# A change to a kernel

A Trainium2 kernel in Tile. Each change is traced through the code before it is run; then its result is given, and at the end why.

## The inputs

From the reference program:

~~~python
D_MODEL = 1024
BATCH = 1
SEQ = 2048
DEPTH = 1
HEAD_DIM = 128
DN_HEADS = D_MODEL // 256
DN_WIDTH = DN_HEADS * HEAD_DIM
CONV_WIDTH = 4
CHUNK = 64
SWA_GROUPS = ((128, 1), (512, 4), (2048, 16))
N_GROUPS = 3
SWA_HEADS = D_MODEL // 256
SWA_WIDTH = SWA_HEADS * HEAD_DIM
ROPE_DIM = HEAD_DIM // 4
ROPE_THETA = 500000.0
N_BRANCHES = 2
EPS = 1e-6
NEG_INF = -1e30
IN_SIZES = (3 * DN_WIDTH, DN_WIDTH, DN_HEADS, DN_HEADS,
            N_GROUPS * SWA_WIDTH, N_GROUPS * SWA_WIDTH, N_GROUPS * SWA_WIDTH, SWA_WIDTH,
            N_BRANCHES * D_MODEL)
IN_COLS = sum(IN_SIZES)
kernel_name = "hybrid_gated_deltanet_dilated_swa_block"
_drawn_inputs = setup_inputs
def setup_inputs(seed: int = 0) -> dict:
    key = jax.random.key(seed)
    ks = jax.random.split(key, 13)
    f32 = jnp.float32
    x = jax.random.normal(ks[0], (BATCH, SEQ, D_MODEL), f32)
    norm_w = 1.0 + 0.02 * jax.random.normal(ks[1], (DEPTH, D_MODEL), f32)
    w_in = jax.random.normal(ks[2], (DEPTH, D_MODEL, IN_COLS), f32) * D_MODEL ** -0.5
    conv_w = jax.random.normal(ks[3], (DEPTH, CONV_WIDTH, 1, 3 * DN_WIDTH), f32) * CONV_WIDTH ** -0.5
    dn_a_log = jnp.log(jax.random.uniform(ks[4], (DEPTH, DN_HEADS), f32, 1.0, 16.0))
    dn_dt_bias = 0.1 * jax.random.normal(ks[5], (DEPTH, DN_HEADS), f32)
    dn_norm_w = 1.0 + 0.02 * jax.random.normal(ks[6], (DEPTH, HEAD_DIM), f32)
    q_norm_w = 1.0 + 0.02 * jax.random.normal(ks[7], (DEPTH, N_GROUPS, HEAD_DIM), f32)
    k_norm_w = 1.0 + 0.02 * jax.random.normal(ks[8], (DEPTH, N_GROUPS, HEAD_DIM), f32)
    w_branch_dn = jax.random.normal(ks[9], (DEPTH, DN_WIDTH, D_MODEL), f32) * DN_WIDTH ** -0.5
    w_branch_swa = jax.random.normal(ks[10], (DEPTH, SWA_WIDTH, D_MODEL), f32) * SWA_WIDTH ** -0.5
    w_out = jax.random.normal(ks[11], (DEPTH, D_MODEL, D_MODEL), f32) * D_MODEL ** -0.5
    return {"x": x, "norm_w": norm_w, "w_in": w_in, "conv_w": conv_w, "dn_a_log": dn_a_log,
            "dn_dt_bias": dn_dt_bias, "dn_norm_w": dn_norm_w, "q_norm_w": q_norm_w, "k_norm_w": k_norm_w,
            "w_branch_dn": w_branch_dn, "w_branch_swa": w_branch_swa, "w_out": w_out}
def setup_inputs(seed=0):
    import zlib
    import numpy as np
    out = dict(_drawn_inputs(seed))
    spreads = {}
    factors = {'norm_w': 5.165,
     'dn_a_log': 3.44,
     'dn_dt_bias': 8.0,
     'dn_norm_w': 8.0,
     'q_norm_w': 8.0,
     'k_norm_w': 8.0}
    for name, (base, spread) in spreads.items():
        noise = np.random.default_rng([zlib.crc32(name.encode()), seed]).standard_normal(out[name].shape)
        drawn = base * np.exp(spread * noise) if base else spread * noise
        out[name] = __import__('jax').numpy.asarray(drawn.astype(out[name].dtype))
    for name, factor in factors.items():
        out[name] = (out[name] * factor).astype(out[name].dtype)
    return out
~~~

## The kernel

This version passes the check below. Parts that the changes do not touch are left out, as marked.

~~~python
import numpy as np
from contextlib import ExitStack
import concourse.bass as bass
from concourse import mybir
F32 = mybir.dt.float32
F32R = mybir.dt.float32r
AF = mybir.ActivationFunctionType
ALU = mybir.AluOpType
PSUM = bass.MemoryType.PSUM
P = 128
T = 2048
D = 1024
KT = D // P
NB = 4
H = 4
G = 3
EPS = 1e-6
NEG = -1e30
SCALE = P ** -0.5
RECW = 704
R_KD, R_KT, R_LO, R_AT, R_QT, R_VS = 0, 128, 256, 320, 448, 576
NIN = 9224
AB_UNIT = (0, 2)
C_DN = 0
C_DNZ = 1536
C_AB = 2048
C_SQ = 2056
C_SK = C_SQ + 1536
C_SV = C_SK + 1536
C_SZ = C_SV + 1536
C_GT = C_SZ + 512
def dr(ap, off, dims):
    return bass.AP(tensor=ap.tensor, offset=ap.offset + off, ap=[list(d) for d in dims])
class Net:
    def __init__(self, ctx, tc, ins, out):
        self.ctx, self.tc, self.nc = ctx, tc, tc.nc
        self.i, self.out = ins, out
    def scratch(self, name, shape):
        return self.tc.dram_tile(shape, F32, name=name)
    def setup(self):
        tc, nc, ctx, i = self.tc, self.nc, self.ctx, self.i
        self.cp = cp = ctx.enter_context(tc.tile_pool(name="const", bufs=1))
        hp = ctx.enter_context(tc.tile_pool(name="hp", bufs=1))
        self.rawp = ctx.enter_context(tc.tile_pool(name="rawp", bufs=3))
        self.ps = ctx.enter_context(tc.tile_pool(name="ps", bufs=2, space=PSUM))
        self.hh = hp.tile([P, NB, KT, 512], F32R, name="hh")
        self.hl = hp.tile([P, NB, KT, 512], F32R, name="hl")
        self.hhf = self.hh.bitcast(F32)
        self.ident = cp.tile([P, P], F32, name="ident")
        self.mhalf = cp.tile([P, 8], F32, name="mhalf")
        nc.vector.memset(self.mhalf, -0.5)
        self.ab = cp.tile([P, 8, 16], F32, name="ab")
# ... lines 53 to 55 left out
        self.gcscr = self.scratch("gcscr", [2 * H * T])
# ... lines 57 to 66 left out
    def split(self, raw, h, l, eng):
        self.nc.scalar.activation(h, raw, AF.Copy)
        eng.tensor_tensor(out=l, in0=raw, in1=h.bitcast(F32), op=ALU.subtract)
    def x_setup(self, xp):
        nc = self.nc
        self.xp = xp
        self.xt, self.xn = {}, {}
        self.x_load(0)
        self.nwb = xp.tile([P, D], F32, name="nwb", bufs=1)
        nc.sync.dma_start(self.nwb, dr(self.i["norm_w"], 0, [[0, P], [1, D]]))
        nc.sync.dma_start(self.ident, self.i["ident"])
        self.x_norm(0)
    def x_load(self, t):
        self.xt[t] = self.xp.tile([P, D], F32, name="xt", bufs=2)
        self.nc.sync.dma_start(self.xt[t], dr(self.i["x"], P * t * D, [[D, P], [1, D]]))
    def x_norm(self, t):
        nc = self.nc
        xt = self.xt.pop(t)
        st = self.xp.tile([P, 2], F32, name="xst", bufs=2)
        xn = self.xn[t] = self.xp.tile([P, D], F32, name="xn", bufs=2)
        nc.scalar.activation(xn, xt, AF.Square, accum_out=st[:, 0:1])
        nc.gpsimd.tensor_scalar(out=st[:, 0:1], in0=st[:, 0:1], scalar1=1.0 / D, scalar2=EPS,
                                op0=ALU.mult, op1=ALU.add)
        nc.gpsimd.tensor_tensor(out=st[:, 1:2], in0=st[:, 0:1], in1=self.mhalf[:, 0:1], op=ALU.pow)
        nc.vector.scalar_tensor_tensor(out=xn, in0=xt, scalar=st[:, 1:2], in1=self.nwb, op0=ALU.mult, op1=ALU.mult)
    def x_trans(self, t):
# ... lines 93 to 95 left out
        for half in range(2):
            pt = self.ps.tile([P, 512], F32, name="mm", bufs=3)
# ... lines 98 to 105 left out
    def swa_setup(self, sp):
        nc, i = self.nc, self.i
        self.sp = sp
        self.mask = sp.tile([P, 384], F32, name="mask", bufs=1)
        self.kq = sp.tile([P, 2, 3, P], F32R, name="kq", bufs=1)
        nc.vector.memset(self.kq[:, :, 0:2, :].bitcast(F32), 0.0)
        self.slot = 0
        self.rope = sp.tile([P, 16, 32], F32, name="rope", bufs=1)
        self.att = []
        self.att_next = 0
    def w384(self, wp, h, g, first=False):
        nc, i = self.nc, self.i
        if h == 0:
            self.wqk = self.sp.tile([P, 2, P], F32, name="wqk", bufs=1)
# ... lines 120 to 122 left out
        wh = wp[0].tile([P, KT, wp[1]], F32R, name="wh")
        wl = wp[0].tile([P, KT, wp[1]], F32R, name="wl")
        yield wh, wl, wqk
        if (h, g) == AB_UNIT:
            raw = self.rawp.tile([P, 4, P], F32, name="raw")[:, 0, 0:KT * 8].rearrange("p (k c) -> p k c", c=8)
            nc.sync.dma_start(raw, dr(i["w_in"], C_AB, [[NIN, P], [P * NIN, KT], [1, 8]]))
            self.split(raw, wh[:, :, 384:], wl[:, :, 384:], nc.gpsimd)
        for k in (0, 4):
            for j, c in enumerate((C_SQ, C_SK, C_SV)):
                raw = self.rawp.tile([P, 4, P], F32, name="raw")
# ... lines 133 to 137 left out
    def s_proj(self, s, ks):
        nc = self.nc
        if s["pr"] is None:
            s["pr"] = self.ps.tile([P, 512], F32, name="mm", bufs=3)
        pr, (wh, wl, _), t = s["pr"], s["w"], s["t"]
        cs = slice((t % 4) * P, (t % 4) * P + P)
        w = 392 if (s["h"], s["g"]) == AB_UNIT else 384
        for k in ks:
            a, b = self.hh[:, t // 4, k, cs], self.hl[:, t // 4, k, cs]
            nc.tensor.matmul(pr[:, :w], a, wh[:, k, :w], start=(k == 0), stop=False)
            nc.tensor.matmul(pr[:, :w], a, wl[:, k, :w], start=False, stop=False)
            nc.tensor.matmul(pr[:, :w], b, wh[:, k, :w], start=False, stop=(k == KT - 1))
    def s_norm(self, s):
        nc, sp, g, t = self.nc, self.sp, s["g"], s["t"]
        pr = s["pr"]
        st = sp.tile([P, 4], F32, name="st", bufs=2)
        if g:
            rec = sp.tile([P, 3, P], F32, name="rec", bufs=2)
            qk, v = rec[:, 0:2, :], rec[:, 2, :]
        else:
            qk = s["qk"] = sp.tile([P, 2, P], F32, name="qk", bufs=3)
            v = s["v"] = sp.tile([P, P], F32, name="v", bufs=6)
# ... lines 160 to 171 left out
        t1 = sp.tile([P, 2, 2, 16], F32, name="t1", bufs=1)
        t2 = sp.tile([P, 2, 2, 16], F32, name="t2", bufs=1)
# ... lines 174 to 183 left out
    def a_load(self, a):
        if a["g"]:
            g, u = a["g"], a["i"]
            off, st = (512 * (u % 4) + u // 4, 4) if g == 1 else (u, 16)
            src = self.rscr[a["h"]][g - 1]
            qk = a["qk"] = self.sp.tile([P, 2, P], F32, name="qk", bufs=3)
            v = a["v"] = self.sp.tile([P, P], F32, name="v", bufs=6)
            self.nc.sync.dma_start(qk.rearrange("p a c -> p (a c)"), dr(src, off * 384, [[st * 384, P], [1, 256]]))
            self.nc.sync.dma_start(v, dr(src, off * 384 + 256, [[st * 384, P], [1, P]]))
        else:
            a["qk"], a["v"] = a["s"]["qk"], a["s"]["v"]
    def a_trans(self, a):
        nc = self.nc
        pt = self.ps.tile([P, 512], F32, name="tp", bufs=2)
        for j in range(2):
            nc.tensor.transpose(pt[:, j * P:(j + 1) * P], a["qk"][:, 1 - j, :], self.ident)
        src = pt[:, :256].rearrange("p (a c) -> p a c", c=P)
        if a["g"] == 2:
            a["kqT"] = self.sp.tile([P, 2, P], F32, name="kqT", bufs=1)
# ... lines 203 to 207 left out
    def a_score(self, a):
        nc, sp, slot = self.nc, self.sp, a["slot"]
        lo, hi = a["span"] = (0, 256) if a["prev"] else (slot * P, slot * P + P)
        sc = self.ps.tile([P, 512], F32, name="sc", bufs=2)
# ... lines 212 to 218 left out
        ol = a["ol"] = sp.tile([P, 130], F32, name="ol", bufs=3)
# ... lines 220 to 223 left out
        p = a["p"] = sp.tile([P, 256], F32, name="p", bufs=2)
        nc.scalar.activation(p[:, lo:hi], sc[:, 256 + lo:256 + hi], AF.Exp, bias=ol[:, 128:129], scale=SCALE,
                             accum_out=ol[:, 129:130])
    def a_ptrans(self, a):
        nc, sp, (lo, hi) = self.nc, self.sp, a["span"]
        pt = self.ps.tile([P, 512], F32, name="tp", bufs=2)
        for c in range(lo, hi, P):
            nc.tensor.transpose(pt[:, c:c + P], a["p"][:, c:c + P], self.ident)
        pT = a["pT"] = sp.tile([P, 256], F32, name="pT", bufs=2)
        nc.scalar.activation(pT[:, lo:hi], pt[:, lo:hi], AF.Copy)
    def a_pv(self, a):
        nc, g, u, slot = self.nc, a["g"], a["i"], a["slot"]
        po = self.ps.tile([P, 512], F32, name="po", bufs=1)
        if a["prev"]:
            nc.tensor.matmul(po[:, :P], a["pT"][:, P - slot * P:256 - slot * P], a["prev"]["v"], start=True, stop=False)
        nc.tensor.matmul(po[:, :P], a["pT"][:, slot * P:slot * P + P], a["v"], start=not a["prev"], stop=True)
        ol = a["ol"]
        nc.vector.tensor_copy(ol[:, :P], po[:, :P])
        row = G * H * 130
        off, st = ((128 * u, 1), (512 * (u % 4) + u // 4, 4), (u, 16))[g]
        nc.sync.dma_start(dr(self.oscr, off * row + (g * H + a["h"]) * 130, [[st * row, P], [1, 130]]), ol)
    def att_add(self, s, step):
        g, h, t = s["g"], s["h"], s["t"]
        if g == 0:
            new = [(t, t > 0, step + 2)]
        elif t < 15:
            return
        else:
            new = [(u, g == 1 and u % 4 > 0, step + 3) for u in range(16)]
        for u, has, ready in new:
            at = max(ready, self.att[-1]["at"] + 1) if self.att else ready
            self.slot = 1 - self.slot
            self.att.append(dict(g=g, h=h, i=u, s=s, at=at, slot=self.slot, prev=self.att[-1] if has else None))
# ... lines 257 to 314 left out
    def att_drain(self):
        while self.att:
            self.att_slots(self.step, 0)
            self.att_slots(self.step, 1)
            self.att_slots(self.step, 2)
            self.step += 1
    def at(self, delay, fn):
        self.ev.append((self.tick + delay, len(self.ev), fn))
    def hook(self):
        self.tick += 1
        while True:
            due = sorted([e for e in self.ev if e[0] <= self.tick], key=lambda e: e[:2])
            if not due:
                return
            self.ev.remove(due[0])
            due[0][2]()
    def att_background(self):
        def go(which):
            if not self.att:
                return
            self.att_slots(self.step, which)
            if which == 2:
                self.step += 1
            self.at(1, lambda: go((which + 1) % 3))
        self.at(1, lambda: go(0))
    def w128(self, c):
        wh = self.wp.tile([P, KT, P], F32R, name="wh1", bufs=2)
        wl = self.wp.tile([P, KT, P], F32R, name="wl1", bufs=2)
        nc = self.nc
        for k in (0, 4):
            raw = self.rawp.tile([P, 4, P], F32, name="raw")
            nc.sync.dma_start(raw, dr(self.i["w_in"], k * P * NIN + c, [[NIN, P], [P * NIN, 4], [1, P]]))
            self.split(raw, wh[:, k:k + 4, :], wl[:, k:k + 4, :], nc.gpsimd)
        return wh, wl
    def cunits(self, units, pre, tail):
        nc = self.nc
        w = self.w128(units[0][0])
        for u, (c, fn) in enumerate(units):
            if u in pre:
                pre[u]()
            wh, wl = w
            for n in range(NB):
                if u + 1 == len(units) and n == 2:
                    tail()
                pr = self.ps.tile([P, 512], F32, name="mm", bufs=3)
                for k in range(KT):
                    a, b = self.hh[:, n, k, :], self.hl[:, n, k, :]
                    nc.tensor.matmul(pr, wh[:, k, :], a, start=(k == 0), stop=False)
                    nc.tensor.matmul(pr, wh[:, k, :], b, start=False, stop=False)
                    nc.tensor.matmul(pr, wl[:, k, :], a, start=False, stop=(k == KT - 1))
                    if k % 2:
                        self.hook()
                fn(n, pr)
                if n == 0 and u + 1 < len(units):
                    w = self.w128(units[u + 1][0])
    def flush(self):
        while self.ev:
            self.hook()
    def dn_setup(self, wp, sm, dp):
        nc, i = self.nc, self.i
        self.wp, self.dp = wp, dp
        self.cw = sm.tile([P, 12, 4], F32, name="cw", bufs=1)
        for j in range(4):
            nc.sync.dma_start(self.cw[:, :, j], dr(i["conv_w"], j * 1536, [[1, P], [P, 12]]))
        self.cmask = sm.tile([P, P], F32, name="cmask", bufs=1)
        nc.sync.dma_start(self.cmask, i["cmask"])
        col = lambda n: sm.tile([P, 64], F32, name=n, bufs=1)
        self.beta, self.ngc, self.nlc, self.egc, self.ek, self.eglb = (
            col(n) for n in ("beta", "ngc", "nlc", "egc", "ek", "eglb"))
        self.nbr, self.ksn, self.vss, self.cq = (col(n) for n in ("nbr", "ksn", "vss", "cq"))
    def ab_math(self):
        nc, i, dp = self.nc, self.i, self.dp
        with self.tc.tile_pool(name="abp", bufs=1) as ap:
            tt = lambda n, w=P: ap.tile([64, w], F32, name=n)
            B, A = tt("B"), tt("A")
            pt = self.ps.tile([P, 512], F32, name="tp", bufs=2)
# ... lines 391 to 397 left out
            V = nc.vector
# ... lines 399 to 402 left out
            nc.scalar.activation(u, y, AF.Abs)
            nc.scalar.activation(u, u, AF.Exp, scale=-1.0)
            V.tensor_scalar(out=s, in0=u, scalar1=2.0, scalar2=None, op0=ALU.add)
            V.reciprocal(s, s)
# ... lines 407 to 420 left out
            V.tensor_copy(s2[:, 1:], gc[:, :P - 1])
            V.tensor_tensor(out=u, in0=gc, in1=s2, op=ALU.subtract)
            V.tensor_tensor(out=e, in0=y, in1=u, op=ALU.subtract)
            V.tensor_tensor(out=u, in0=gc, in1=u, op=ALU.subtract)
            V.tensor_tensor(out=s2, in0=s2, in1=u, op=ALU.subtract)
            V.tensor_tensor(out=e, in0=e, in1=s2, op=ALU.add)
            V.tensor_tensor_scan(out=u, data0=q, data1=e, initial=0.0, op0=ALU.mult, op1=ALU.add)
            nc.sync.dma_start(dr(self.gcscr, 0, [[P, 64], [1, P]]), gc)
            nc.sync.dma_start(dr(self.gcscr, H * T, [[P, 64], [1, P]]), u)
            V.tensor_scalar(out=B, in0=B, scalar1=-80.0, scalar2=None, op0=ALU.max)
            nc.scalar.activation(B, B, AF.Exp, scale=-1.0)
            V.tensor_scalar(out=B, in0=B, scalar1=1.0, scalar2=None, op0=ALU.add)
            V.reciprocal(B, B)
# ... lines 434 to 436 left out
            V.tensor_tensor(out=e1, in0=gc, in1=u, op=ALU.add)
            nc.scalar.activation(e1, e1, AF.Exp)
            V.scalar_tensor_tensor(out=e2, in0=ng, scalar=gc[:, P - 1:P], in1=nl, op0=ALU.add, op1=ALU.add)
            nc.scalar.activation(e2, e2, AF.Exp, bias=u[:, P - 1:P])
            V.tensor_copy(e3, e1[:, 127:128].to_broadcast([64, P]))
            pt = self.ps.tile([P, 512], F32, name="tp", bufs=2)
            id64 = self.ident[:64, :64]
            for j, (src, dst) in enumerate(((B, self.beta), (ng, self.ngc), (e1, self.egc), (e2, self.ek), (nl, self.nlc))):
                nc.tensor.transpose(pt[:, j * 64:(j + 1) * 64], src, id64)
                V.tensor_copy(dst, pt[:, j * 64:(j + 1) * 64])
            nc.tensor.matmul(pt[:, 320:384], e3, id64, start=True, stop=True)
            V.tensor_copy(self.eglb, pt[:, 320:384])
    def conv(self, n, ct, pr, dst):
        nc, dp = self.nc, self.dp
        xr = dp.tile([P, 515], F32, name="xr", bufs=2)
        if n == 0:
            nc.gpsimd.memset(xr[:, 0:3], 0.0)
        else:
            nc.vector.tensor_copy(xr[:, 0:3], self.xr[:, 512:515])
        self.xr = xr
        nc.scalar.activation(xr[:, 3:515], pr, AF.Copy)
        acc = dp.tile([P, 512], F32, name="acc", bufs=2)
        w = self.cw[:, ct, :]
        nc.scalar.activation(acc, pr, AF.Identity, scale=w[:, 3:4])
        for j in (2, 1, 0):
            nc.vector.scalar_tensor_tensor(out=acc, in0=xr[:, j:j + 512], scalar=w[:, j:j + 1], in1=acc,
                                           op0=ALU.mult, op1=ALU.add)
        nc.scalar.activation(dst, acc, AF.Tanh, scale=0.5)
        nc.vector.scalar_tensor_tensor(out=dst, in0=dst, scalar=1.0, in1=acc, op0=ALU.add, op1=ALU.mult)
    def recput(self, n, h, col, width, src, parts=P):
        self.nc.sync.dma_start(dr(self.rec, n * 4 * P * H * RECW + h * RECW + col,
                                  [[H * RECW, parts], [P * H * RECW, 4], [1, width]]), src)
    def k_block(self, h, n, pr):
        nc, dp = self.nc, self.dp
        if n == 0:
            self.kT = dp.tile([P, T], F32, name="kT", bufs=1)
            self.E = dp.tile([P, 16, P], F32, name="E", bufs=1)
        kT, E = self.kT[:, n * 512:(n + 1) * 512], self.E
        self.conv(n, 4 + h, pr, kT)
        self.recput(n, h, R_KT, P, kT.rearrange("p (a c) -> p a c", c=P))
        gcb = dp.tile([P, 2, 4, P], F32, name="gcb", bufs=1)
        nc.sync.dma_start(gcb.rearrange("p a b c -> p a (b c)"),
                          dr(self.gcscr, h * T + n * 512, [[0, P], [H * T, 2], [1, 512]]))
        En = E[:, n * 4:n * 4 + 4, :]
        nc.vector.tensor_tensor(out=gcb[:, 1], in0=gcb[:, 1], in1=self.cmask.unsqueeze(1).to_broadcast([P, 4, P]),
                                op=ALU.add)
        for t in range(4):
            c = h * 16 + n * 4 + t
            nc.vector.scalar_tensor_tensor(out=gcb[:, 0, t], in0=gcb[:, 0, t], scalar=self.ngc[:, c:c + 1],
                                           in1=gcb[:, 1, t], op0=ALU.add, op1=ALU.add)
            nc.scalar.activation(En[:, t, :], gcb[:, 0, t], AF.Exp, bias=self.nlc[:, c:c + 1])
        ss = dp.tile([P, 12], F32, name="ss", bufs=2)
        kd = dp.tile([P, 4, P], F32, name="st4", bufs=2)
        def pe(t0):
            pt = self.ps.tile([P, 512], F32, name="tp", bufs=2)
            for t in (t0, t0 + 1):
                nc.tensor.transpose(pt[:, (t - t0) * P:(t - t0 + 1) * P], kT[:, t * P:(t + 1) * P], self.ident)
            for t in (t0, t0 + 1):
                c = h * 16 + n * 4 + t
                a = pt[:, (t - t0) * P:(t - t0 + 1) * P]
                nc.scalar.activation(kd[:, t, :], a, AF.Square, accum_out=ss[:, t:t + 1])
                nc.scalar.activation(kd[:, t, :], a, AF.Identity, scale=self.ek[:, c:c + 1])
            if t0 == 2:
                fin()
        def fin():
            cs = slice(h * 16 + n * 4, h * 16 + n * 4 + 4)
            self.recput(n, h, R_KD, P, kd)
            G = nc.gpsimd
            G.tensor_scalar(out=ss[:, 0:4], in0=ss[:, 0:4], scalar1=4 * EPS, scalar2=None, op0=ALU.add)
            G.tensor_tensor(out=ss[:, 4:8], in0=ss[:, 0:4], in1=self.mhalf[:, 0:4], op=ALU.pow)
            G.tensor_tensor(out=ss[:, 8:12], in0=ss[:, 4:8], in1=self.beta[:, cs], op=ALU.mult)
            G.tensor_scalar(out=self.vss[:, cs], in0=ss[:, 8:12], scalar1=0.5, scalar2=None, op0=ALU.mult)
            G.tensor_tensor(out=ss[:, 8:12], in0=ss[:, 8:12], in1=ss[:, 4:8], op=ALU.mult)
            G.tensor_scalar(out=self.nbr[:, cs], in0=ss[:, 8:12], scalar1=-1.0, scalar2=None, op0=ALU.mult)
            G.tensor_tensor(out=self.ksn[:, cs], in0=self.nbr[:, cs], in1=self.egc[:, cs], op=ALU.mult)
        self.at(8, lambda: pe(0))
        self.at(9, lambda: pe(2))
    def q_block(self, h, n, pr):
        nc, dp = self.nc, self.dp
        qT = dp.tile([P, 512], F32, name="qT", bufs=2)
        self.conv(n, h, pr, qT)
        self.recput(n, h, R_QT, P, qT.rearrange("p (a c) -> p a c", c=P))
        kT, E = self.kT, self.E
        ss = dp.tile([P, 12], F32, name="ss", bufs=2)
        sq = dp.tile([P, P], F32, name="sq", bufs=1)
        kqh = dp.tile([P, 4, 2, P], F32R, name="kqh", bufs=1)
        kql = dp.tile([P, 4, 2, P], F32R, name="kql", bufs=1)
        la = dp.tile([P, 4, 2, P], F32, name="la", bufs=1)
        kv, qv = (a.rearrange("p (a c) -> p a c", c=P) for a in (kT[:, n * 512:(n + 1) * 512], qT))
        nc.scalar.activation(kqh[:, :, 0, :], kv, AF.Copy)
        nc.gpsimd.tensor_tensor(out=kql[:, :, 0, :], in0=kv, in1=kqh[:, :, 0, :].bitcast(F32), op=ALU.subtract)
        nc.scalar.activation(kqh[:, :, 1, :], qv, AF.Copy)
        nc.vector.tensor_tensor(out=kql[:, :, 1, :], in0=qv, in1=kqh[:, :, 1, :].bitcast(F32), op=ALU.subtract)
        def pe(t0):
            pt = self.ps.tile([P, 512], F32, name="tp", bufs=2)
            pk = self.ps.tile([P, 512], F32, name="sc", bufs=2)
            for t in (t0, t0 + 1):
                b = pk[:, (t - t0) * 256:(t - t0) * 256 + 256]
                rh, rl = (a[:, t].rearrange("p a c -> p (a c)") for a in (kqh, kql))
                nc.tensor.transpose(pt[:, (t - t0) * P:(t - t0 + 1) * P], qT[:, t * P:(t + 1) * P], self.ident)
                nc.tensor.matmul(b, kqh[:, t, 0, :], rh, start=True, stop=False)
                nc.tensor.matmul(b, kqh[:, t, 0, :], rl, start=False, stop=False)
                nc.tensor.matmul(b, kql[:, t, 0, :], rh, start=False, stop=True)
            for t in (t0, t0 + 1):
                nc.scalar.activation(sq, pt[:, (t - t0) * P:(t - t0 + 1) * P], AF.Square, accum_out=ss[:, t:t + 1])
            nc.vector.tensor_tensor(out=la[:, t0:t0 + 2], in0=pk.rearrange("p (a b c) -> p a b c", b=2, c=P),
                                    in1=E[:, n * 4 + t0:n * 4 + t0 + 2, :].unsqueeze(2).to_broadcast([P, 2, 2, P]),
                                    op=ALU.mult)
            if t0 == 2:
                cs = slice(h * 16 + n * 4, h * 16 + n * 4 + 4)
                lt = la[:, :, 0, :]
                self.recput(n, h, R_AT, P, la[:, :, 1, :])
                self.recput(n, h, R_LO, 64, lt[0:64, :, 64:128], 64)
                for s in (0, 1):
                    nc.sync.dma_start(dr(self.lscr, ((h * 16 + n * 4) * 2 + s) * 4096, [[64, 64], [8192, 4], [1, 64]]),
                                      lt[s * 64:(s + 1) * 64, :, s * 64:(s + 1) * 64])
                G = nc.gpsimd
                G.tensor_scalar(out=ss[:, 0:4], in0=ss[:, 0:4], scalar1=4 * EPS, scalar2=None, op0=ALU.add)
                G.tensor_tensor(out=ss[:, 4:8], in0=ss[:, 0:4], in1=self.mhalf[:, 0:4], op=ALU.pow)
                G.tensor_scalar(out=self.cq[:, cs], in0=ss[:, 4:8], scalar1=SCALE, scalar2=None, op0=ALU.mult)
        self.at(8, lambda: pe(0))
        self.at(9, lambda: pe(2))
    def v_block(self, h, n, pr):
        nc, dp = self.nc, self.dp
        vT = dp.tile([P, 512], F32, name="qT", bufs=2)
        self.conv(n, 8 + h, pr, vT)
        vs = dp.tile([P, 4, P], F32, name="st4", bufs=2)
        def pe():
            pt = self.ps.tile([P, 512], F32, name="tp", bufs=2)
            for t in range(4):
                nc.tensor.transpose(pt[:, t * P:(t + 1) * P], vT[:, t * P:(t + 1) * P], self.ident)
            for t in range(4):
                c = h * 16 + n * 4 + t
                nc.scalar.activation(vs[:, t, :], pt[:, t * P:(t + 1) * P], AF.Identity, scale=self.vss[:, c:c + 1])
            self.recput(n, h, R_VS, P, vs)
        self.at(8, pe)
    def nb_out(self):
        nc = self.nc
        pt = self.ps.tile([P, 512], F32, name="tp", bufs=2)
        nc.tensor.transpose(pt[:64, :P], self.nbr, self.ident)
        t = self.dp.tile([64, P], F32, name="nbt", bufs=1)
        nc.vector.tensor_copy(t, pt[:64, :P])
        nc.sync.dma_start(dr(self.nbscr, 0, [[P, 64], [1, P]]), t)
    def inverse(self, ip, done):
        nc = self.nc
        M = ip.tile([P, 64, 64], F32, name="M", bufs=1)
        Z = ip.tile([P, 4096], F32, name="Z", bufs=1)
        nb = ip.tile([P, 64], F32, name="nb", bufs=1)
        nc.sync.dma_start(nb, dr(self.nbscr, 0, [[64, P], [1, 64]]))
        nc.sync.dma_start(Z, dr(self.lscr, 0, [[4096, P], [1, 4096]]))
        V = nc.vector
        V.tensor_tensor(out=M, in0=Z.rearrange("p (j i) -> p i j", i=64), in1=nb.unsqueeze(2).to_broadcast([P, 64, 64]),
                        op=ALU.mult)
        V.memset(M[:, 0, :], 0.0)
        V.memset(M[:, 0, 0:1], 1.0)
        def row(i):
            if i == 64:
                nc.sync.dma_start(dr(self.vscr, 0, [[4096, P], [1, 4096]]), M.rearrange("p c i -> p (c i)"))
                zt = Z.rearrange("p (i c) -> p i c", c=64)
                nc.scalar.activation(zt[:, 0:32, :], M.rearrange("p c i -> p i c")[:, 0:32, :], AF.Copy)
                V.tensor_copy(zt[:, 32:64, :], M.rearrange("p c i -> p i c")[:, 32:64, :])
                nc.sync.dma_start(dr(self.tscr, 0, [[4096, P], [1, 4096]]), Z)
                done()
                return
            pr = Z[:, :i * i].rearrange("p (c j) -> p c j", j=i)
            V.tensor_tensor(out=pr, in0=M[:, 0:i, 0:i], in1=M[:, i, 0:i].unsqueeze(1).to_broadcast([P, i, i]), op=ALU.mult)
            V.memset(M[:, i, :], 0.0)
            V.memset(M[:, i, i:i + 1], 1.0)
            V.tensor_reduce(out=M[:, 0:i, i:i + 1], in_=pr, axis=mybir.AxisListType.X, op=ALU.add)
            self.at(max(1, round((2 * i * i / 960.0 + 0.5) / 1.3)), lambda: row(i + 1))
        self.at(1, lambda: row(1))
    def scan(self, qp, done):
        nc = self.nc
        S = [qp.tile([P, P], F32, name=f"S{h}", bufs=1) for h in range(H)]
        for h in range(H):
            nc.gpsimd.memset(S[h], 0.0)
        vb = [qp.tile([P, H, P], F32, name=f"vb{j}", bufs=1) for j in range(2)]
        lo = [qp.tile([64, H, 64], F32, name=f"lo{j}", bufs=1) for j in range(2)]
        for j in range(2):
            nc.gpsimd.memset(vb[j], 0.0)
        t1 = [qp.tile([64, H, 64], F32, name=f"t1{j}", bufs=1) for j in range(2)]
        rec = {}
        def load(t):
            rec[t] = r = qp.tile([P, H, RECW], F32, name="rec", bufs=2)
            src = lambda col, w: dr(self.rec, t * P * H * RECW + col, [[H * RECW, P], [RECW, H], [1, w]])
            nc.sync.dma_start(r[:, :, 0:256], src(0, 256))
            nc.sync.dma_start(r[:, :, R_AT:RECW], src(R_AT, RECW - R_AT))
            nc.sync.dma_start(lo[t % 2],
                              dr(self.rec, t * P * H * RECW + R_LO, [[H * RECW, 64], [RECW, H], [1, 64]]))
            nc.sync.dma_start(t1[t % 2], dr(self.tscr, t * 2 * 4096, [[64, 64], [32 * 4096, H], [1, 64]]))
            for s in (0, 1):
                nc.sync.dma_start(vb[t % 2][s * 64:(s + 1) * 64, :, s * 64:(s + 1) * 64],
                                  dr(self.vscr, (t * 2 + s) * 4096, [[64, 64], [32 * 4096, H], [1, 64]]))
        def prep(t, half):
# ... lines 631 to 633 left out
            if half == 0:
                pz = self.ps.tile([P, 512], F32, name="sc", bufs=2)
                for h in range(H):
                    nc.tensor.matmul(pz[64:P, h * 64:h * 64 + 64], l[0:64, h, :], t1[t % 2][:, h, :], start=True, stop=True)
                z = self.zs = qp.tile([P, H, 64], F32, name="zs", bufs=1)
# ... lines 639 to 641 left out
            else:
                pz = self.ps.tile([P, 512], F32, name="sc", bufs=2)
# ... lines 644 to 647 left out
        def stage(t, g, st, x):
# ... lines 649 to 652 left out
            if st == 0:
                p1 = self.ps.tile([P, 512], F32, name="sc", bufs=2)
                qs = x["qs"] = qp.tile([P, 256], F32, name="qs", bufs=2)
                rr = x["r"] = qp.tile([P, 256], F32, name="rr", bufs=2)
# ... lines 657 to 665 left out
            elif st == 1:
                p2 = x["p2"] = self.ps.tile([P, 512], F32, name="tp", bufs=2)
                for j, h in enumerate(hs):
                    nc.tensor.matmul(p2[:, sl(j)], vb[t % 2][:, h, :], x["r"][:, sl(j)], start=True, stop=True)
                vn = x["vn"] = qp.tile([P, 256], F32, name="vn", bufs=2)
                nc.scalar.activation(vn, p2[:, :256], AF.Copy)
            elif st == 2:
                p4 = self.ps.tile([P, 512], F32, name="po", bufs=1)
# ... lines 674 to 683 left out
                os = qp.tile([P, 256], F32, name="os", bufs=2)
                ss = qp.tile([P, 8], F32, name="oss", bufs=2)
                for j, h in enumerate(hs):
                    nc.scalar.activation(os[:, sl(j)], o[:, sl(j)], AF.Square, accum_out=ss[:, j:j + 1])
                G = nc.gpsimd
# ... lines 689 to 718 left out
    def z_block(self, i, n, pr):
        nc = self.nc
        t = self.gp.tile([P, 512], F32, name="gt", bufs=2)
        nc.scalar.activation(t, pr, AF.Tanh, scale=0.5)
        nc.vector.scalar_tensor_tensor(out=t, in0=t, scalar=1.0, in1=pr, op0=ALU.add, op1=ALU.mult)
        nc.sync.dma_start(dr(self.zscr, i * P * T + n * 512, [[T, P], [1, 512]]), t)
    def g_block(self, i, n, pr):
        nc = self.nc
        t = self.gp.tile([P, 512], F32, name="gt", bufs=2)
        nc.scalar.activation(t, pr, AF.Tanh, scale=0.5)
        nc.sync.dma_start(dr(self.gscr, i * P * T + n * 512, [[T, P], [1, 512]]), t)
    def fin_setup(self, fp):
        nc, i = self.nc, self.i
        self.fp = fp
        self.dnw = fp.tile([P, 1], F32, name="dnw", bufs=1)
        nc.sync.dma_start(self.dnw, dr(i["dn_norm_w"], 0, [[1, P], [1, 1]]))
        nc.vector.tensor_scalar(out=self.dnw, in0=self.dnw, scalar1=0.5, scalar2=None, op0=ALU.mult)
        half = lambda a, j: a[:, 2 * j:2 * j + 2].rearrange("p n k c -> p (n k c)").rearrange("p (k c) -> p k c", c=D)
        self.wbh, self.wbl = half(self.hh, 0), half(self.hl, 0)
        self.woh, self.wol = half(self.hh, 1), half(self.hl, 1)
    def w_fin(self, which, k0, m):
        nc, i = self.nc, self.i
        raw = self.fp.tile([P, 4, P], F32, name="raw2", bufs=3) if k0 else self.rawp.tile([P, 4, P], F32, name="raw")
        src = (i["w_branch_dn"] if k0 == 0 else i["w_branch_swa"]) if which == 0 else i["w_out"]
        off = 0 if which == 0 else k0 * P * D
        nc.sync.dma_start(raw, dr(src, off + m * P, [[D, P], [P * D, 4], [1, P]]))
        h, l = ((self.wbh, self.wbl), (self.woh, self.wol))[which]
        hv, lv = h[:, k0:k0 + 4, m * P:(m + 1) * P], l[:, k0:k0 + 4, m * P:(m + 1) * P]
        nc.scalar.activation(hv, raw, AF.Copy)
        eng = nc.gpsimd if (k0 and m % 2) else nc.vector
        eng.tensor_tensor(out=lv, in0=raw, in1=hv.bitcast(F32), op=ALU.subtract)
    def combine(self, t):
        nc, fp, V = self.nc, self.fp, self.nc.vector
        oc = fp.tile([P, G, H, 130], F32, name="oc", bufs=1)
        nc.sync.dma_start(oc.rearrange("p g h c -> p (g h c)"), dr(self.oscr, t * P * G * H * 130, [[G * H * 130, P], [1, G * H * 130]]))
        sm = fp.tile([P, 4, 12], F32, name="cs", bufs=1)
# ... lines 755 to 764 left out
        o = fp.tile([P, H, P], F32, name="osw", bufs=2)
# ... lines 766 to 771 left out
    def o_load(self, t, x):
        nc, fp = self.nc, self.fp
        od = fp.tile([P, H, P], F32, name="od", bufs=2)
        nc.sync.dma_start(od.rearrange("p h c -> p (h c)"), dr(self.odn, t * P * 512, [[512, P], [1, 512]]))
        x[t] = (od, self.combine(t))
    def o_prep(self, t, b, x, oh, ol):
        nc, fp = self.nc, self.fp
        z = fp.tile([P, H, P], F32, name="z", bufs=2)
        nc.sync.dma_start(z, dr(self.zscr, b * 4 * P * T + t * P, [[T, P], [P * T, 4], [1, P]]))
        pt = self.ps.tile([P, 512], F32, name="tp", bufs=2)
        for h in range(H):
            nc.tensor.transpose(pt[:, h * P:(h + 1) * P], x[t][b][:, h, :], self.ident)
        nc.vector.scalar_tensor_tensor(out=z, in0=pt.rearrange("p (h c) -> p h c", c=P),
                                       scalar=(0.5 if b else self.dnw), in1=z, op0=ALU.mult, op1=ALU.mult)
        hv, lv = oh[:, b * 4:b * 4 + 4, (t % 2) * P:(t % 2) * P + P], ol[:, b * 4:b * 4 + 4, (t % 2) * P:(t % 2) * P + P]
        nc.scalar.activation(hv, z, AF.Copy)
        nc.gpsimd.tensor_tensor(out=lv, in0=z, in1=hv.bitcast(F32), op=ALU.subtract)
    def fin_y(self, nb, m, oh, ol, mh, ml):
        nc, fp = self.nc, self.fp
        gt = fp.tile([P, 2, 256], F32, name="gt4", bufs=3)
        nc.sync.dma_start(gt, dr(self.gscr, m * P * T + nb * 256, [[T, P], [8 * P * T, 2], [1, 256]]))
        pr = self.ps.tile([P, 512], F32, name="mm", bufs=3)
# ... lines 794 to 806 left out
    def fin_out(self, t, half, mh, ml):
        nc, lp = self.nc, self.lp
        xt = lp.tile([P, 512], F32, name="xo", bufs=2)
        nc.sync.dma_start(xt, dr(self.i["x"], t * P * D + half * 512, [[D, P], [1, 512]]))
        pr = self.ps.tile([P, 512], F32, name="mm", bufs=3)
# ... lines 812 to 818 left out
        ot = lp.tile([P, 512], F32, name="ot", bufs=2)
        nc.vector.scalar_tensor_tensor(out=ot, in0=pr, scalar=0.5, in1=xt, op0=ALU.mult, op1=ALU.add)
        nc.sync.dma_start(dr(self.out, t * P * D + half * 512, [[D, P], [1, 512]]), ot)
    def o_start(self, nb, x, d=0):
        oh = self.fp.tile([P, KT, 256], F32R, name="oh", bufs=1)
        ol = self.fp.tile([P, KT, 256], F32R, name="ol2", bufs=1)
        for j, (t, b) in enumerate(((2 * nb, 0), (2 * nb, 1), (2 * nb + 1, 0), (2 * nb + 1, 1))):
            self.at(d + 2 * j, lambda t=t, b=b: self.o_prep(t, b, x, oh, ol))
        if d == 0:
            self.hook()
        return oh, ol
    def run(self):
        from functools import partial
        tc = self.tc
        tile_ = dict(reuse_waits="tile")
        pool = lambda st, name, side="left": st.enter_context(tc.tile_pool(name=name, bufs=1, side=side, **tile_))
# ... lines 835 to 841 left out
        def get_b():
            if not wpb:
                wpb.append(pool(wst, "wpb"))
            return wpb[0]
        self.swa([(h, g) for g in range(G) for h in range(H)], [lambda: (wpa, 392), lambda: (get_b(), 384)], xst)
        wst.close()
        cst, smst, dst, ist, qst, fst = (ExitStack() for _ in range(6))
        sm = pool(cst, "sm")
        wp = pool(cst, "w1")
        self.gp = pool(cst, "gp")
        self.dn_setup(wp, sm, self.gp)
        self.att_background()
        self.at(2, self.ab_math)
        xo = {}
        def open_dn():
            while self.att:
                self.hook()
            sws.close()
            self.dp = pool(dst, "dp", "right")
        def start_inverse():
            self.nb_out()
            dst.close()
            self.inverse(pool(ist, "ip", "right"), start_scan)
        def start_scan():
            ist.close()
            self.scan(pool(qst, "qp", "right"), start_fin)
        def start_fin():
            qst.close()
            self.fin_setup(pool(fst, "fp", "right"))
            self.o_load(0, xo)
            self.at(8, lambda: self.o_load(1, xo))
            self.at(12, lambda: xo.update(o0=self.o_start(0, xo)))
        pieces = [(0, k0, m) for m in range(8) for k0 in (0, 4)] + [(1, k0, m) for m in range(8) for k0 in (0, 4)]
        pieces.reverse()
        def take(n):
            for _ in range(n):
                if pieces:
                    self.w_fin(*pieces.pop())
        def tail():
            for j in range(8):
                self.at(j + 1, lambda: take(2))
        zu = [(C_DNZ + j * P, partial(self.z_block, j)) for j in range(4)]
        zu += [(C_SZ + j * P, partial(self.z_block, 4 + j)) for j in range(4)]
        gu = [(C_GT + j * P, partial(self.g_block, j)) for j in range(16)]
        du = []
        for h in range(H):
            for j, f in ((1, self.k_block), (0, self.q_block), (2, self.v_block)):
                du.append((C_DN + j * 512 + h * P, partial(f, h)))
        first, rest = zu[:3], zu[3:] + gu
        self.cunits(first + du + rest, {3: open_dn, 15: lambda: self.at(9, start_inverse)}, tail)
        self.flush()
# ... lines 893 to 896 left out
        for nb in range(nbk):
            mh = self.lp.tile([P, KT, 256], F32R, name="mh", bufs=1)
            ml = self.lp.tile([P, KT, 256], F32R, name="ml", bufs=1)
            if nb + 1 < nbk:
                d = 0 if nb else 8
                self.at(4 + d, lambda: self.o_load(2 * nb + 2, xo))
                self.at(10 + d, lambda: self.o_load(2 * nb + 3, xo))
            for m in range(8):
                self.fin_y(nb, m, oh, ol, mh, ml)
# ... lines 906 to 914 left out
def consts():
    ident = np.eye(P, dtype=np.float32)
    o = np.arange(P)
    cur = np.where(o[None, :] <= o[:, None], 0.0, NEG)
    mask = np.concatenate([cur, np.where(o[None, :] >= o[:, None], 0.0, NEG), cur], axis=1).astype(np.float32)
    inv = np.float32(500000.0) ** (-np.arange(0, 32, 2, dtype=np.float32) / np.float32(32))
    pos = np.arange(T, dtype=np.float32).reshape(16, P).T
    ang = (pos[:, :, None] * inv.astype(np.float32)).astype(np.float64)
    c, s = np.cos(ang), np.sin(ang)
    rope = np.concatenate([c, s], axis=2).astype(np.float32)
    cmask = np.where(o[None, :] >= o[:, None], 0.0, NEG).astype(np.float32)
    return {"cmask": cmask, "ident": ident, "mask": mask, "rope": rope}
_INS = ["x", "norm_w", "w_in", "conv_w", "dn_a_log", "dn_dt_bias", "dn_norm_w", "q_norm_w", "k_norm_w",
        "w_branch_dn", "w_branch_swa", "w_out"]
def kernel(**inputs):
# ... lines 930 to 936 left out
    for name, a in data.items():
        arrays[f"in_{name}_dram"] = a
        ins[name] = nc.dram_tensor(f"in_{name}_dram", a.shape, mybir.dt.from_np(a.dtype), kind="ExternalInput").ap()
    out = nc.dram_tensor("out_0_dram", (1, T, D), F32, kind="ExternalOutput").ap()
# ... lines 941 to 946 left out
~~~

## The check

Each version is built for the chip and then run in the instruction-level simulator with its race detector on. The run must end, and the outputs must be finite and agree with the reference within bounds. A version can fail by a data race, a semaphore race, a deadlock, NaN or inf, wrong values, a read of memory that it has not written, or a refusal by the build. The simulator fills memory that was never written with NaN and refuses most reads of bytes that still belong to an earlier tile. Tile gives a tile its slot at its first write; tiles of one tag take their slots in the order in which the code first writes them, while other ready work may be reordered; a deadlock over slots is found when the kernel is built. The race detector takes semaphore waits and drains, with what follows from them, as order. Queue order serves between TensorE's matmuls and transposes, except in the row-tile case below; on another engine it does not order a compute instruction's write after an earlier compute instruction's read, whatever the distance. It also counts as data races, when nothing orders them, two engines on one PSUM bank and 32-partition quadrant, reads included; two matmuls from different row tiles of one tiling mode into one bank and quadrant; and two Pool instructions in which different Q7 cores both read or both write the same 16 partitions, the cores being counted from each operand's start partition. A wait on an engine's compute instruction covers its earlier compute instructions. Most reads of SBUF or PSUM bytes last written under another tensor's name are refused, padding included.

## Change 1, to the kernel above

~~~diff
--- before.py
+++ after.py
@@ -446,7 +446,7 @@
                 V.tensor_copy(dst, pt[:, j * 64:(j + 1) * 64])
             nc.tensor.matmul(pt[:, 320:384], e3, id64, start=True, stop=True)
             V.tensor_copy(self.eglb, pt[:, 320:384])
-    def conv(self, n, ct, pr, dst):
+    def conv(self, n, ct, pr, dst, then):
         nc, dp = self.nc, self.dp
         xr = dp.tile([P, 515], F32, name="xr", bufs=2)
         if n == 0:
@@ -461,32 +461,48 @@
         for j in (2, 1, 0):
             nc.vector.scalar_tensor_tensor(out=acc, in0=xr[:, j:j + 512], scalar=w[:, j:j + 1], in1=acc,
                                            op0=ALU.mult, op1=ALU.add)
-        nc.scalar.activation(dst, acc, AF.Tanh, scale=0.5)
-        nc.vector.scalar_tensor_tensor(out=dst, in0=dst, scalar=1.0, in1=acc, op0=ALU.add, op1=ALU.mult)
+        def gate():
+            nc.scalar.activation(dst, acc, AF.Tanh, scale=0.5)
+            nc.vector.scalar_tensor_tensor(out=dst, in0=dst, scalar=1.0, in1=acc, op0=ALU.add, op1=ALU.mult)
+            then()
+        self.at(3, gate)
     def recput(self, n, h, col, width, src, parts=P):
         self.nc.sync.dma_start(dr(self.rec, n * 4 * P * H * RECW + h * RECW + col,
                                   [[H * RECW, parts], [P * H * RECW, 4], [1, width]]), src)
+    def e_chain(self, h, period, n=0):
+        if h == H:
+            return
+        nc, dp = self.nc, self.dp
+        gcb = dp.tile([P, 2, 4, P], F32, name="gcb", bufs=1)
+        nc.sync.dma_start(gcb.rearrange("p a b c -> p a (b c)"),
+                          dr(self.gcscr, h * T + n * 512, [[0, P], [H * T, 2], [1, 512]]))
+        def low():
+            nc.gpsimd.tensor_tensor(out=gcb[:, 1], in0=gcb[:, 1],
+                                    in1=self.cmask.unsqueeze(1).to_broadcast([P, 4, P]), op=ALU.add)
+        def high():
+            E = self.E[h, n] = dp.tile([P, 4, P], F32, name="E", bufs=4)
+            for t in range(4):
+                c = h * 16 + n * 4 + t
+                nc.vector.scalar_tensor_tensor(out=gcb[:, 0, t], in0=gcb[:, 0, t], scalar=self.ngc[:, c:c + 1],
+                                               in1=gcb[:, 1, t], op0=ALU.add, op1=ALU.add)
+            for t in range(4):
+                c = h * 16 + n * 4 + t
+                nc.scalar.activation(E[:, t, :], gcb[:, 0, t], AF.Exp, bias=self.nlc[:, c:c + 1])
+        self.at(4, low)
+        self.at(5, high)
+        if n + 1 < NB:
+            self.at(period, lambda: self.e_chain(h, period, n + 1))
     def k_block(self, h, n, pr):
         nc, dp = self.nc, self.dp
         if n == 0:
             self.kT = dp.tile([P, T], F32, name="kT", bufs=1)
-            self.E = dp.tile([P, 16, P], F32, name="E", bufs=1)
-        kT, E = self.kT[:, n * 512:(n + 1) * 512], self.E
-        self.conv(n, 4 + h, pr, kT)
-        self.recput(n, h, R_KT, P, kT.rearrange("p (a c) -> p a c", c=P))
-        gcb = dp.tile([P, 2, 4, P], F32, name="gcb", bufs=1)
-        nc.sync.dma_start(gcb.rearrange("p a b c -> p a (b c)"),
-                          dr(self.gcscr, h * T + n * 512, [[0, P], [H * T, 2], [1, 512]]))
-        En = E[:, n * 4:n * 4 + 4, :]
-        nc.vector.tensor_tensor(out=gcb[:, 1], in0=gcb[:, 1], in1=self.cmask.unsqueeze(1).to_broadcast([P, 4, P]),
-                                op=ALU.add)
-        for t in range(4):
-            c = h * 16 + n * 4 + t
-            nc.vector.scalar_tensor_tensor(out=gcb[:, 0, t], in0=gcb[:, 0, t], scalar=self.ngc[:, c:c + 1],
-                                           in1=gcb[:, 1, t], op0=ALU.add, op1=ALU.add)
-            nc.scalar.activation(En[:, t, :], gcb[:, 0, t], AF.Exp, bias=self.nlc[:, c:c + 1])
+        kT = self.kT[:, n * 512:(n + 1) * 512]
         ss = dp.tile([P, 12], F32, name="ss", bufs=2)
         kd = dp.tile([P, 4, P], F32, name="st4", bufs=2)
+        def then():
+            self.recput(n, h, R_KT, P, kT.rearrange("p (a c) -> p a c", c=P))
+            self.at(6, lambda: pe(0))
+            self.at(7, lambda: pe(2))
         def pe(t0):
             pt = self.ps.tile([P, 512], F32, name="tp", bufs=2)
             for t in (t0, t0 + 1):
@@ -509,38 +525,40 @@
             G.tensor_tensor(out=ss[:, 8:12], in0=ss[:, 8:12], in1=ss[:, 4:8], op=ALU.mult)
             G.tensor_scalar(out=self.nbr[:, cs], in0=ss[:, 8:12], scalar1=-1.0, scalar2=None, op0=ALU.mult)
             G.tensor_tensor(out=self.ksn[:, cs], in0=self.nbr[:, cs], in1=self.egc[:, cs], op=ALU.mult)
-        self.at(8, lambda: pe(0))
-        self.at(9, lambda: pe(2))
+        self.conv(n, 4 + h, pr, kT, then)
     def q_block(self, h, n, pr):
         nc, dp = self.nc, self.dp
         qT = dp.tile([P, 512], F32, name="qT", bufs=2)
-        self.conv(n, h, pr, qT)
-        self.recput(n, h, R_QT, P, qT.rearrange("p (a c) -> p a c", c=P))
-        kT, E = self.kT, self.E
+        kT = self.kT
         ss = dp.tile([P, 12], F32, name="ss", bufs=2)
         sq = dp.tile([P, P], F32, name="sq", bufs=1)
         kqh = dp.tile([P, 4, 2, P], F32R, name="kqh", bufs=1)
         kql = dp.tile([P, 4, 2, P], F32R, name="kql", bufs=1)
         la = dp.tile([P, 4, 2, P], F32, name="la", bufs=1)
         kv, qv = (a.rearrange("p (a c) -> p a c", c=P) for a in (kT[:, n * 512:(n + 1) * 512], qT))
-        nc.scalar.activation(kqh[:, :, 0, :], kv, AF.Copy)
-        nc.gpsimd.tensor_tensor(out=kql[:, :, 0, :], in0=kv, in1=kqh[:, :, 0, :].bitcast(F32), op=ALU.subtract)
-        nc.scalar.activation(kqh[:, :, 1, :], qv, AF.Copy)
-        nc.vector.tensor_tensor(out=kql[:, :, 1, :], in0=qv, in1=kqh[:, :, 1, :].bitcast(F32), op=ALU.subtract)
+        def then():
+            self.recput(n, h, R_QT, P, qT.rearrange("p (a c) -> p a c", c=P))
+            for j, src in enumerate((kv, qv)):
+                nc.scalar.activation(kqh[:, :, j, :], src, AF.Copy)
+                nc.gpsimd.tensor_tensor(out=kql[:, :, j, :], in0=src, in1=kqh[:, :, j, :].bitcast(F32),
+                                        op=ALU.subtract)
+            self.at(6, lambda: pe(0))
+            self.at(7, lambda: pe(2))
         def pe(t0):
             pt = self.ps.tile([P, 512], F32, name="tp", bufs=2)
             pk = self.ps.tile([P, 512], F32, name="sc", bufs=2)
             for t in (t0, t0 + 1):
+                nc.tensor.transpose(pt[:, (t - t0) * P:(t - t0 + 1) * P], qT[:, t * P:(t + 1) * P], self.ident)
+            for t in (t0, t0 + 1):
                 b = pk[:, (t - t0) * 256:(t - t0) * 256 + 256]
                 rh, rl = (a[:, t].rearrange("p a c -> p (a c)") for a in (kqh, kql))
-                nc.tensor.transpose(pt[:, (t - t0) * P:(t - t0 + 1) * P], qT[:, t * P:(t + 1) * P], self.ident)
                 nc.tensor.matmul(b, kqh[:, t, 0, :], rh, start=True, stop=False)
                 nc.tensor.matmul(b, kqh[:, t, 0, :], rl, start=False, stop=False)
                 nc.tensor.matmul(b, kql[:, t, 0, :], rh, start=False, stop=True)
             for t in (t0, t0 + 1):
                 nc.scalar.activation(sq, pt[:, (t - t0) * P:(t - t0 + 1) * P], AF.Square, accum_out=ss[:, t:t + 1])
             nc.vector.tensor_tensor(out=la[:, t0:t0 + 2], in0=pk.rearrange("p (a b c) -> p a b c", b=2, c=P),
-                                    in1=E[:, n * 4 + t0:n * 4 + t0 + 2, :].unsqueeze(2).to_broadcast([P, 2, 2, P]),
+                                    in1=self.E[h, n][:, t0:t0 + 2, :].unsqueeze(2).to_broadcast([P, 2, 2, P]),
                                     op=ALU.mult)
             if t0 == 2:
                 cs = slice(h * 16 + n * 4, h * 16 + n * 4 + 4)
@@ -554,12 +572,10 @@
                 G.tensor_scalar(out=ss[:, 0:4], in0=ss[:, 0:4], scalar1=4 * EPS, scalar2=None, op0=ALU.add)
                 G.tensor_tensor(out=ss[:, 4:8], in0=ss[:, 0:4], in1=self.mhalf[:, 0:4], op=ALU.pow)
                 G.tensor_scalar(out=self.cq[:, cs], in0=ss[:, 4:8], scalar1=SCALE, scalar2=None, op0=ALU.mult)
-        self.at(8, lambda: pe(0))
-        self.at(9, lambda: pe(2))
+        self.conv(n, h, pr, qT, then)
     def v_block(self, h, n, pr):
         nc, dp = self.nc, self.dp
         vT = dp.tile([P, 512], F32, name="qT", bufs=2)
-        self.conv(n, 8 + h, pr, vT)
         vs = dp.tile([P, 4, P], F32, name="st4", bufs=2)
         def pe():
             pt = self.ps.tile([P, 512], F32, name="tp", bufs=2)
@@ -569,7 +585,9 @@
                 c = h * 16 + n * 4 + t
                 nc.scalar.activation(vs[:, t, :], pt[:, t * P:(t + 1) * P], AF.Identity, scale=self.vss[:, c:c + 1])
             self.recput(n, h, R_VS, P, vs)
-        self.at(8, pe)
+        self.conv(n, 8 + h, pr, vT, lambda: self.at(5, pe))
+        if n == 0:
+            self.e_chain(h + 1, 8)
     def nb_out(self):
         nc = self.nc
         pt = self.ps.tile([P, 512], F32, name="tp", bufs=2)
@@ -858,6 +876,8 @@
                 self.hook()
             sws.close()
             self.dp = pool(dst, "dp", "right")
+            self.E = {}
+            self.e_chain(0, 6)
         def start_inverse():
             self.nb_out()
             dst.close()
@@ -888,7 +908,7 @@
             for j, f in ((1, self.k_block), (0, self.q_block), (2, self.v_block)):
                 du.append((C_DN + j * 512 + h * P, partial(f, h)))
         first, rest = zu[:3], zu[3:] + gu
-        self.cunits(first + du + rest, {3: open_dn, 15: lambda: self.at(9, start_inverse)}, tail)
+        self.cunits(first + du + rest, {3: open_dn, 15: lambda: self.at(12, start_inverse)}, tail)
         self.flush()
         cst.close()
         self.lp = pool(fst, "lp")
~~~

### Trace

1. The hunks, in order.
 - `conv` takes `then`. The Tanh and the multiply into `dst` move into `gate`, run three ticks later, and `gate` ends with `then()`.
 - New `e_chain`: tag gcb (bufs=1), the mask add moved to gpsimd, and tag E now [P, 4, P] with bufs=4, kept in the dict `self.E[h, n]`.
 - `k_block`: no E work; recput moves into `then`; `pe` runs 6 and 7 ticks after the gate.
 - `q_block`: recput and the kqh/kql split move into `then`; both subtracts are on gpsimd; transposes precede the matmuls; E is read from the dict.
 - `v_block`: `pe` runs 5 ticks after the gate; at n == 0 it starts `e_chain(h + 1, 8)`.
 - `open_dn` starts `e_chain(0, 6)`; `start_inverse` moves from 9 to 12.

2. Clock. `cunits` calls `hook` on odd k, so 4 ticks per n and 16 per unit; `fn(n, pr)` follows the fourth. Let a block be called at tick c. The gate is at c+3, k and q `pe` at c+9 and c+10, and v `pe` at c+8. The next n is called at c+4. An event added inside a hook has a delay of at least 1 in this change, so none is missed.

3. Does `acc` survive until the gate? bufs=2. acc(n) is written at c and last read at c+3; acc(n+1) is first written at c+4 and acc(n+2) at c+8. `xr` is read wholly at c and by the 3-column copy at c+4, while its slot returns at c+8. The PSUM tile `pr` is read only by the two undelayed activations, so its mm slot is held no longer.

4. `qT`, bufs=2, shared by q and v. Its first write is now the Tanh in `gate`. qT(n) is written at c+3 and last read at c+10; qT(n+2) is written at c+11. At the seam, let v(h,0) be called at S: q(h,3) is written at S-1 and read to S+6, v(0) is written at S+3 and read at S+8, v(1) is written at S+7, and v(2) at S+11. Every reader is emitted before the write that reuses its slot.

5. `kT`, bufs=1. k(h,3) is called four ticks before q(h,0), so its gate is one tick before. `q_block` captures `kT = self.kT` at the call, and the kv copy is emitted at c+3, after all four gates of that head. The last read of kT(h), in q(h,3)'s `then`, is at S-1. k(h+1,0) is called at S+16 and writes at S+19. The k closures hold their own slice, so rebinding `self.kT` harms none.

6. Is a slot cycle possible on `kqh` and `kql`, bufs=1? The writes of n are at c+3, the reads by `pe` at c+9 and c+10, and the first write of n+1 at c+7. Thus kqh(n+1) is written in the code before `pe(n)` is emitted, and must wait for `pe(2)` of n. Does `pe(n)` need anything behind that write? It needs qT(n), kqh(n) and kql(n), written at c+3; one tp and one sc slot per half, whose previous users in this phase have their readers emitted right with them; la and sq, next written at c+13; and E from much earlier. None depends on kqh(n+1). The scheduler may place the ready `pe` work ahead of the blocked copy, so the dependency graph has no cycle. The conv at c+8 needs only mm, xr and acc, which step 3 shows free.

7. `ss` and `st4`, bufs=2. Both are first written inside `pe`. k(n) fills its kd at c+9 and c+10 and k(n+2) at c+17. The first vs is at S+8, long after k's. From v to k: v(3) writes at S+20 and k(h+1,0) at S+25. q's ss begins at c+9 with its reads at c+10.

8. E: written before read, and under the right key? For h=0, with X the tick at `open_dn`, `high` runs at X+5, X+11, X+17 and X+23. q(0,0) is called at X+20 and reads at X+29. For h+1 the writes are at S+5, S+13, S+21 and S+29; q(h+1,0) is called at S+32 and reads at S+41. All four keys exist by then. Slot reuse: E(h,3) is last read at q(h,3)+10 = S+6, and the fourth new E is needed at S+29; E(h,0) finished long before S+5. Four tiles suffice. `e_chain(4, 8)` returns on `h == H`.

9. gcb, bufs=1: DMA at e, `low` at e+4, `high` at e+5, next DMA at e+6 or e+8. `gcscr`, `ngc` and `nlc` come from `ab_math`, queued with `self.at(2, self.ab_math)` before unit 0; `open_dn` is at unit 3, tick 48 or later, so those writes are emitted first. `cmask` is loaded in `dn_setup`. The values are the same expression as before.

10. Operand legality. The gpsimd add touches only SBUF: gcb in place and the broadcast cmask. The second kql subtract has SBUF operands and an F32R output, the form already used for j=0. All start at partition 0, so each Q7 core stays on its own 16 partitions. Cross-engine orders, such as gpsimd to vector on `gcb[:, 1]`, are data dependencies that Tile gives semaphores.

11. PSUM order in q `pe`. The transposes go to the tp bank and the matmuls to the sc bank. In sc, group t0 is complete before group t0+1 issues `start=True`. The Trainium skill's PSUM page says this clears the bits of the bank but not data, so the finished sums remain.

12. Space: E was 16·128·4 = 8192 B per partition and is now 4·2048 = 8192 B. No tile grows.

13. Pool close. v(3,3) is called at Y, the same tick as `pre[15]`. Its gate is at Y+3 and its `pe` at Y+8, and `start_inverse` closes dp at Y+12. The last e_chain ended earlier, and `nbr` was finished by k(3,3). Later units use gp.

14. Does the three-tick shift reach `tail`? The row delays sum to 26+20+24+24+30+30+14 = 168, plus 1, so the scan starts at Y+181. The last unit is the 21st after Y, and its n == 2 is at Y+328, so the first `take` is at Y+329. That needs `wbh` from `fin_setup`. This leaves 148 ticks for the scan, against 151 before. The scan's spacing is in left-out lines, so this margin cannot be closed from print; nothing printed shows it exceeded.

15. Weighing. The riskiest new access is `self.E[h, n]` in the delayed `pe`; it is closed by `self.e_chain(0, 6)` in `open_dn` for h=0 and by `self.e_chain(h + 1, 8)` at v's n == 0 for the later heads, where the last block is written twelve ticks ahead of the new head's first read. The kqh wait has no cycle. The remaining doubt is the unseen scan length. The forecast is a pass.

Verdict before the run: it passes the check (chance of passing: 86 in 100).

### Result

The version passed the check. It also gave the right result on a Trainium2 chip.

## Why change 1 passed

A near version was refused by the build:

~~~text
ValueError: Not enough space for pool "dp" with 61.1875 kb per partition, max_allocated=0 in MemoryType.SB. There was 49.625 kb per partition left
  Pool allocated at kernel.py:857
  line 968, in kernel: with ExitStack() as ctx:
~~~

From that version to this one (the hunks that bear on the fault; 2 others are left out):

~~~diff
--- before.py
+++ after.py
@@ -470,30 +470,27 @@
         self.nc.sync.dma_start(dr(self.rec, n * 4 * P * H * RECW + h * RECW + col,
                                   [[H * RECW, parts], [P * H * RECW, 4], [1, width]]), src)
-    def e_load(self):
-        if self.e_next < H * NB:
-            h, n = divmod(self.e_next, NB)
-            self.e_next += 1
-            gcb = self.dp.tile([P, 2, 4, P], F32, name="gcb", bufs=2)
-            self.nc.sync.dma_start(gcb.rearrange("p a b c -> p a (b c)"),
-                                   dr(self.gcscr, h * T + n * 512, [[0, P], [H * T, 2], [1, 512]]))
-            self.e_in.append((h, n, gcb))
-    def e_step(self):
-        if not self.e_in:
+    def e_chain(self, h, period, n=0):
+        if h == H:
             return
-        nc = self.nc
-        h, n, gcb = self.e_in.pop(0)
-        if n == 0:
-            self.E[h] = self.dp.tile([P, 16, P], F32, name="E", bufs=2)
-        En = self.E[h][:, n * 4:n * 4 + 4, :]
-        nc.gpsimd.tensor_tensor(out=gcb[:, 1], in0=gcb[:, 1], in1=self.cmask.unsqueeze(1).to_broadcast([P, 4, P]),
-                                op=ALU.add)
-        for t in range(4):
-            c = h * 16 + n * 4 + t
-            nc.vector.scalar_tensor_tensor(out=gcb[:, 0, t], in0=gcb[:, 0, t], scalar=self.ngc[:, c:c + 1],
-                                           in1=gcb[:, 1, t], op0=ALU.add, op1=ALU.add)
-        for t in range(4):
-            c = h * 16 + n * 4 + t
-            nc.scalar.activation(En[:, t, :], gcb[:, 0, t], AF.Exp, bias=self.nlc[:, c:c + 1])
-        self.at(4, self.e_load)
+        nc, dp = self.nc, self.dp
+        gcb = dp.tile([P, 2, 4, P], F32, name="gcb", bufs=1)
+        nc.sync.dma_start(gcb.rearrange("p a b c -> p a (b c)"),
+                          dr(self.gcscr, h * T + n * 512, [[0, P], [H * T, 2], [1, 512]]))
+        def low():
+            nc.gpsimd.tensor_tensor(out=gcb[:, 1], in0=gcb[:, 1],
+                                    in1=self.cmask.unsqueeze(1).to_broadcast([P, 4, P]), op=ALU.add)
+        def high():
+            E = self.E[h, n] = dp.tile([P, 4, P], F32, name="E", bufs=4)
+            for t in range(4):
+                c = h * 16 + n * 4 + t
+                nc.vector.scalar_tensor_tensor(out=gcb[:, 0, t], in0=gcb[:, 0, t], scalar=self.ngc[:, c:c + 1],
+                                               in1=gcb[:, 1, t], op0=ALU.add, op1=ALU.add)
+            for t in range(4):
+                c = h * 16 + n * 4 + t
+                nc.scalar.activation(E[:, t, :], gcb[:, 0, t], AF.Exp, bias=self.nlc[:, c:c + 1])
+        self.at(4, low)
+        self.at(5, high)
+        if n + 1 < NB:
+            self.at(period, lambda: self.e_chain(h, period, n + 1))
     def k_block(self, h, n, pr):
         nc, dp = self.nc, self.dp
@@ -564,5 +559,5 @@
                 nc.scalar.activation(sq, pt[:, (t - t0) * P:(t - t0 + 1) * P], AF.Square, accum_out=ss[:, t:t + 1])
             nc.vector.tensor_tensor(out=la[:, t0:t0 + 2], in0=pk.rearrange("p (a b c) -> p a b c", b=2, c=P),
-                                    in1=E[:, n * 4 + t0:n * 4 + t0 + 2, :].unsqueeze(2).to_broadcast([P, 2, 2, P]),
+                                    in1=self.E[h, n][:, t0:t0 + 2, :].unsqueeze(2).to_broadcast([P, 2, 2, P]),
                                     op=ALU.mult)
             if t0 == 2:
@@ -592,6 +587,6 @@
             self.recput(n, h, R_VS, P, vs)
         self.conv(n, 8 + h, pr, vT, lambda: self.at(5, pe))
-        if h + 1 < H:
-            self.at(4, self.e_step)
+        if n == 0:
+            self.e_chain(h + 1, 8)
     def nb_out(self):
         nc = self.nc
~~~

The easiest thing to break is the space of pool `dp`. Computing E a head ahead means that new E tiles are written while the previous head's E may still be read. The near version bought this with `name="E", bufs=2` on [P, 16, P] (16384 B) and `name="gcb", bufs=2` (8192 B), and the build refused it: 61.1875 kb asked, 49.625 kb left.

This version has `E = self.E[h, n] = dp.tile([P, 4, P], F32, name="E", bufs=4)`, 8192 B, and gcb with bufs=1, 4096 B. That is 12 KiB less, so `dp` asks 49.1875 kb and fits with 448 B to spare. Adding up the printed `dp` tags, each tile padded to 32 B (xr 2080, ss 64), gives the same 50368 B. The kernel before the change had equal E and gcb bytes. The limit comes from the message, the sizes from the code.

The smaller slots are safe because reuse goes by n-block. With v(h,0) called at S, `self.e_chain(h + 1, 8)` writes E at S+5, S+13, S+21 and S+29. The old tiles are last read at S-6, S-2, S+2 and S+6, and the first read of the new head is at S+41. The single gcb is reloaded only after `high` is emitted.

The trace in hindsight. The forecast was right. Steps 8 and 12 decided it: step 8 showed that four E tiles suffice, and step 12 that 8192 B replaces 8192 B. Step 12 did not form the pool total, where only 448 B remain; zero growth in unchanged tags still closes it. Step 14's row delays recount to 168, and its 148 ticks against 151 hold. That step rested on the left-out scan spacing, and the pass settles that the later start still fits. Step 6's doubt about a cycle through kqh is settled by the build for this version. The separate run on the chip gave the right result too.

To carry over. When a tile is computed earlier than before, check both its extra lifetime and its bytes: splitting it into per-block tiles can keep the pool's total unchanged, and the slots can be reused when that closes no dependency cycle, as when each block's last read is emitted before the write that reuses its slot.
